# A change to a kernel

A Trainium2 kernel in raw Bass. Each change is traced through the code before it is run; then its result is given, and at the end why.

## The inputs

From the reference program:

~~~python
D_MODEL = 1024
BATCH = 1
SEQ = 512
DEPTH = 1
MLSTM_HEADS = 4
MLSTM_HEAD_DIM = D_MODEL // MLSTM_HEADS
MLSTM_WIDTH = MLSTM_HEADS * MLSTM_HEAD_DIM
MLSTM_CONV = 4
MLSTM_CHUNK = 128
ATTN_GROUPS = ((128, 1), (512, 4), (2048, 16))
ATTN_HEADS_PER_GROUP = 8
ATTN_HEAD_DIM = 64
ATTN_N_GROUPS = len(ATTN_GROUPS)
ATTN_HEADS = ATTN_N_GROUPS * ATTN_HEADS_PER_GROUP
ATTN_WIDTH = ATTN_HEADS * ATTN_HEAD_DIM
ATTN_OUT = ATTN_HEADS_PER_GROUP * ATTN_HEAD_DIM
ATTN_BLOCK = 128
N_BUCKETS = 32
MAX_DISTANCE = 2048
D_FF = -(-8 * D_MODEL // (3 * 256)) * 256
EPS = 1e-6
IN_SIZES = (MLSTM_WIDTH, MLSTM_WIDTH, MLSTM_WIDTH, 2 * MLSTM_HEADS, MLSTM_WIDTH,
            ATTN_WIDTH, ATTN_WIDTH, ATTN_WIDTH, 2 * D_MODEL)
IN_WIDTH = sum(IN_SIZES)
GLA_HEADS = 4
GLA_DK = 128
GLA_DV = 256
GLA_GATE_RANK = 16
GLA_TAU = 16.0
GLA_CHUNK = 64
NSA_HEADS = 8
NSA_GROUPS = 2
NSA_REP = NSA_HEADS // NSA_GROUPS
NSA_DH = 64
NSA_CMP_LEN = 32
NSA_CMP_STRIDE = 16
NSA_SLC_LEN = 64
def setup_inputs(seed=0):
    out = dict(first_inputs(seed))
    for name, value in second_inputs(seed + 1).items():
        if name != "x":
            out[name + "_2"] = value
    return out
def setup_inputs(seed=0):
    import zlib
    import numpy as np
    out = dict(_drawn_inputs(seed))
    spreads = {}
    factors = {'conv_b': 5.586, 'mlstm_norm_g': 4.632, 'nsa_cmp_pe_k_2': 29.98, 'norm_ffn_g': 3.435}
    for name, (base, spread) in spreads.items():
        noise = np.random.default_rng([zlib.crc32(name.encode()), seed]).standard_normal(out[name].shape)
        drawn = base * np.exp(spread * noise) if base else spread * noise
        out[name] = jnp.asarray(drawn.astype(out[name].dtype))
    for name, factor in factors.items():
        out[name] = (out[name] * factor).astype(out[name].dtype)
    return out
~~~

## The kernel

This version passes the check below. Parts that the changes do not touch are left out, as marked.

~~~python
import numpy as np
import concourse.bass as bass
from concourse import mybir
from contextlib import ExitStack
D = 1024
S = 512
DFF = 2816
NR = 3
NW = 3
FFN_PARTS = [(0, 8), (8, 16), (16, 22)]
EPS = 1e-6
NEG = -1e30
COLS = {}
_at = 0
for _name, _n in [("mix_g", 8), ("conv_w", 64), ("conv_b", 16), ("mnorm", 8), ("ffn_g", 8), ("final_g", 8),
                  ("pre2", 8), ("post2", 8), ("fpre2", 8), ("fpost2", 8), ("balpha", 4), ("glag", 2),
                  ("bif", 2), ("eps", 1), ("one", 1), ("nhalf", 4), ("pek", 32), ("pev", 32)]:
    COLS[_name] = _at
    _at += _n
NCOL = _at
CON = {}
_at = 0
# ... lines 23 to 26 left out
NCON = _at
def unit_order():
    u = []
    def add(name, j, k0=0, k=8):
        u.append((name, j, k0, k))
    def ffn(sfx):
        for a, b in FFN_PARTS:
            for t in range(a, b):
                add("gate" + sfx, t)
                add("up" + sfx, t)
            for j in range(8):
                add("down" + sfx, j, a, b - a)
    def head(h):
        for n in ("qm", "km", "vm"):
            for j in (0, 1):
                add(n, 2 * h + j)
    def pair(hp):
        for g in range(3):
            for n in ("qa", "ka", "va"):
                add(n, 4 * g + hp)
# ... lines 47 to 67 left out
    def ghead(h):
        for n, j in (("gv", 2 * h), ("gv", 2 * h + 1), ("gq", h), ("gk", h)):
            add(n, j)
# ... lines 71 to 89 left out
_MARKS = []
BUSY_DVE = ("qm", "km", "vm", "om", "qa", "ka", "va", "gb", "nq", "kc", "vc", "ks", "vs",
            "kw", "vw", "mg", "pg", "mn")
class Queue:
    def __init__(self, sem):
        self.sem, self.n, self.items, self.seen = sem, 0, [], {}
    def wait(self, *tokens):
        for t in tokens:
            if t is None:
                continue
            if isinstance(t, list):
                self.wait(*t)
                continue
            sem, v = t
            if self.seen.get(id(sem), 0) < v:
                self.seen[id(sem)] = v
                self.items.append((None, sem, v))
    def op(self, fn, *tokens):
        self.wait(*tokens)
        self.n += 1
        self.items.append((fn, self.sem, 1))
        return (self.sem, self.n)
    def quiet(self, fn, *tokens):
        self.wait(*tokens)
        self.items.append((fn, None, 0))
    def dma(self, fn, chan, *tokens):
        self.wait(*tokens)
        chan[1] += 16
        self.items.append((fn, chan[0], 16))
        return (chan[0], chan[1])
    def last(self):
        return (self.sem, self.n) if self.n else None
    def replay(self, eng):
        for fn, sem, v in self.items:
            if fn is None:
                eng.wait_ge(sem, v)
            elif sem == 'mark':
                _MARKS.append((fn, prev.ins.name))
            elif sem is None:
                prev = fn()
            else:
                prev = fn()
                prev.then_inc(sem, v)
def build(nc, xT_d, wst_d, con_d, col_d, relb_d, oh_d, wa2_d, w2_d, out_d, scr_d):
# ... lines 134 to 136 left out
    ALU = mybir.AluOpType
    ACT = mybir.ActivationFunctionType
    AX = mybir.AxisListType.X
    ctx = ExitStack()
    with ctx:
        def sb(name, shape, dt=f32):
            return ctx.enter_context(nc.sbuf_tensor(name, shape, dt))
        def sem(name):
            return ctx.enter_context(nc.semaphore(name))
        ARN = 20288
        XT = sb("XT", [128, 8, 512])
        HH = sb("HH", [128, 8, 512], r32)
        HL = sb("HL", [128, 8, 512], r32)
        AH = sb("AH", [128, 8, 512], r32)
        AL = sb("AL", [128, 8, 512], r32)
        RAW = sb("RAW", [128, NR, 1024])
        WH = sb("WH", [128, NW, 1024], r32)
        WL = sb("WL", [128, NW, 1024], r32)
        C = sb("C", [128, NCON])
        COL = sb("COL", [128, NCOL])
        AR = sb("AR", [128, ARN])
        PS = ctx.enter_context(nc.psum_tensor("PS", [128, 8, 512], f32))
        PE = Queue(sem("s_pe"))
        AC = Queue(sem("s_act"))
        DV = Queue(sem("s_dve"))
        GP = Queue(sem("s_pool"))
        SP = Queue(sem("s_sp"))
# ... lines 164 to 172 left out
        V, A, T, G = nc.vector, nc.scalar, nc.tensor, nc.gpsimd
        RB = sb("RB", [128, 512])[:, :]
        VT = sb("VT", [128, 512])
        GT = sb("GT", [128, 96])
        HX, AX_ = (HH, HL), (AH, AL)
        def f(ap):
            return ap.bitcast(f32)
        def col(name, j=0, p0=0, p1=128, n=1):
            return COL[p0:p1, COLS[name] + j:COLS[name] + j + n]
        def con(name, a=0, b=None, p0=0, p1=128):
            n = {"ident": 128, "big": 128, "mean": 128, "sel": 512, "ba": 512, "bc": 124, "m01": 124, "glam": 64}[name]
            return C[p0:p1, CON[name] + a:CON[name] + (n if b is None else b)]
        class Arena:
            def __init__(self, at):
                self.at = at
            def __call__(self, n):
                o = self.at
                self.at += n
                assert self.at <= ARN, self.at
                return AR[:, o:o + n]
        def ident(n=128):
            return con("ident", 0, n, 0, n)
        def act(out, in_, func, *tok, **kw):
            return AC.op(lambda: A.activation(out, in_, func, **kw), *tok)
        def acopy(out, in_, *tok, scale=1.0):
            return AC.op(lambda: A.activation(out, in_, ACT.Copy, scale=scale), *tok)
        def tt(out, a, b, op, *tok):
            return DV.op(lambda: V.tensor_tensor(out, a, b, op), *tok)
        def ts(out, a, s1, s2, op0, op1, *tok):
            return DV.op(lambda: V.tensor_scalar(out, a, s1, s2, op0, op1), *tok)
        def stt(out, a, s, b, op0, op1, *tok):
            return DV.op(lambda: V.scalar_tensor_tensor(out=out, in0=a, scalar=s, in1=b, op0=op0, op1=op1), *tok)
        def ptt(out, a, b, op, *tok):
            return GP.op(lambda: G.tensor_tensor(out, a, b, op), *tok)
        def vcopy(out, in_, *tok):
            return DV.op(lambda: V.tensor_copy(out, in_), *tok)
        def mm(out, l, r, start, stop, *tok, inc=False):
            fn = lambda: T.matmul(out, l, r, start=start, stop=stop)
            return PE.op(fn, *tok) if inc else PE.quiet(fn, *tok)
        def tp(out, in_, idn, *tok, inc=False):
            fn = lambda: T.transpose(out, in_, idn)
            return PE.op(fn, *tok) if inc else PE.quiet(fn, *tok)
        free = [None] * 8
        class Ring:
            def __init__(self, banks):
                self.banks, self.i = banks, 0
            def take(self):
                b = self.banks[self.i % len(self.banks)]
                self.i += 1
                return b, free[b]
        PR = Ring([0, 1])
        TR = Ring([5, 6])
        SB = [2, 3, 4]
        OB = 7
# ... lines 227 to 229 left out
        def raw_unit(i):
            return order[i][0] in ("w1k", "w1v")
# ... lines 232 to 264 left out
        def open_unit(key):
            i = started[0]
            started[0] += 1
            assert order[i] == key, (order[i], key)
            while len(split_done) < min(i + NW, len(order)) and len(split_done) - NW < len(used):
                split_next()
            return i
        class Filler:
            def __init__(self, gens, points):
                self.gens, self.total, self.points = list(gens), 4 * len(gens), points
                self.acc = self.done = 0
            def step(self):
                while self.gens:
                    try:
                        next(self.gens[0])
                        return
                    except StopIteration:
                        self.gens.pop(0)
            def __call__(self, w=1):
                self.acc += w * self.total / self.points
                while self.done < int(self.acc + 1e-6):
                    self.step()
                    self.done += 1
            def drain(self):
                while self.gens:
                    self.step()
                flush()
        last_unit = [None]
        pending = []
        hooks = []
        def flush():
            while pending:
                pending.pop(0)()
        def together(*gens):
            gens = list(gens)
            while gens:
                for g in list(gens):
                    try:
                        next(g)
                    except StopIteration:
                        gens.remove(g)
        def run(gen):
            try:
                while True:
                    next(gen)
            except StopIteration as e:
                return e.value
        def proj(*a):
            return run(gproj(*a))
        def gproj(name, j, X, xtok, k0=0, nk=8):
            i = open_unit((name, j, k0, nk))
            b, fr = PR.take()
            XH, XL = X
            PE.wait(fr, split_done[i])
            t = None
            for k in range(nk):
# ... lines 321 to 334 left out
        def split_from(bank_or_sb, XH, XL, j, *tok):
            th = acopy(XH[:, j, :], bank_or_sb, *tok)
            tl = tt(XL[:, j, :], bank_or_sb, f(XH[:, j, :]), ALU.subtract, th, *tok)
            return [th, tl]
        s_col = AC.dma(lambda: nc.scalar.dma_start(COL[:, :], col_d), d_col)
        s_c = AC.dma(lambda: nc.scalar.dma_start(C[:, :], con_d), d_con)
# ... lines 341 to 346 left out
        def mark(name):
            PE.items.append((name, 'mark', 0))
        def fence():
            F = [PE.last(), AC.last(), DV.last(), GP.last()]
            GP.wait(*F)
            AC.wait(*F)
            DV.wait(*F)
            return F
        class Stats:
            def __init__(self, sq, acc):
                self.sq, self.acc, self.n, self.last, self.t = sq, acc, 0, [None, None], None
            def add(self, src, *tok, scale=1.0):
                q = self.n % 2
                dst = self.acc if self.n == 0 else self.sq[q]
                t1 = act(dst, src, ACT.Square, *tok, self.last[q], scale=scale)
                self.t = t1 if self.n == 0 else ptt(self.acc, self.acc, dst, ALU.add, t1, self.t)
                self.last[q] = None if self.n == 0 else self.t
                self.n += 1
            def fold(self):
                b, fr = TR.take()
                return b, mm(PS[:, b, :], con("mean"), self.acc, True, True, self.t, fr, s_c, inc=True)
        RBT = [None]
        def rms(stats, dst=None, *tok):
            b, tm = stats.fold()
            tmp = stats.sq[0]
            tl = act(tmp, PS[:, b, :], ACT.Ln, tm, stats.last[0], bias=col("eps"))
            free[b] = tl
            d = RB if dst is None else dst
            te = act(d, tmp, ACT.Exp, tl, *tok, scale=-0.5)
            if dst is None:
                RBT[0] = te
            return te
        def power(dst, src, scale, *tok, n=1):
            t = GP.op(lambda: G.tensor_scalar(dst, src, scale, EPS, ALU.mult, ALU.add), *tok)
            return ptt(dst, dst, col("nhalf", 0, n=n), ALU.pow, t)
        def scaled(dst, b, t, *tok, p0=0, p1=128, scale=None):
            if scale is None:
                return tt(dst, PS[p0:p1, b, :], RB[p0:p1, :], ALU.mult, t, RBT[0], *tok)
            return stt(dst, PS[p0:p1, b, :], scale, RB[p0:p1, :], ALU.mult, ALU.mult, t, RBT[0], *tok)
        def operand(j, src, g, X, *tok):
            th = act(X[0][:, j, :], src, ACT.Copy, *tok, scale=g)
            tl = stt(X[1][:, j, :], src, g, f(X[0][:, j, :]), ALU.mult, ALU.subtract, th, *tok)
            return [th, tl]
        st0 = Stats([AR[:, 0:512], AR[:, 512:1024]], AR[:, 1024:1536])
        GG = COL[:, COLS["pre2"]:COLS["pre2"] + 8]
        AC.wait(s_col)
        DV.wait(s_col)
        GP.wait(s_col)
        tgg = tt(GG, COL[:, COLS["final_g"]:COLS["final_g"] + 8], COL[:, COLS["pre2"]:COLS["pre2"] + 8], ALU.mult)
        htok = []
        for j in range(8):
            htok.append(operand(j, XT[:, j, :], col("mix_g", j), HX, xtok[j]))
            st0.add(XT[:, j, :], xtok[j])
            if j in (1, 3):
                split_next()
        AC.wait(s_c)
        DV.wait(s_c)
        hooks.append(lambda: rms(st0))
        SLOT = [AR[:, 4608 * i:4608 * (i + 1)] for i in range(2)]
        ar = Arena(4608)
# ... lines 407 to 416 left out
        WT = ar(1280)
# ... lines 418 to 437 left out
            def end():
                mq[(h, name, j)] = conv_free[1] = stt(dst, th_, 1.0, yc, ALU.add, ALU.mult, t4, last_att.get(h - 2))
            pending.append(end)
            yield
        vt_free = [None]
        def to_tokens(src, dst3, tsrc, *tok):
            b, fr = TR.take()
            for t_ in range(4):
                x = tp(PS[:, b, t_ * 128:(t_ + 1) * 128], src[:, t_ * 128:(t_ + 1) * 128], ident(), tsrc, fr,
                       inc=(t_ == 3))
            free[b] = vcopy(dst3, PS[:, b, :].rearrange("p (t e) -> p t e", t=4), x, *tok)
            return x, free[b]
        def vproj(h, j):
            b, t = yield from gproj("vm", 2 * h + j, HX, htok)
            t1 = scaled(yf, b, t, vt_free[0])
            free[b] = t1
            def end():
                x, y = to_tokens(yf, hv[h % 2].rearrange("p (t e) -> p t e", t=4)[:, :, j * 128:(j + 1) * 128], t1,
                                 last_att.get(h - 2))
                vt_free[0] = x
                mq[(h, "vm", j)] = y
            pending.append(end)
            yield
        def sig_tile(done, dst, b, t, *tok):
            t0 = scaled(dst, b, t, *tok)
            free[b] = t0
            t1 = act(dst, dst, ACT.Tanh, t0, scale=0.5)
            pending.append(lambda: done(ts(dst, dst, 0.5, 0.5, ALU.mult, ALU.add, t1)))
        so_free = [None, None]
        def oproj(h, j):
            b, t = yield from gproj("om", 2 * h + j, HX, htok)
            sig_tile(lambda x: mq.update({(h, "om", j): x}), so[:, j * 512:(j + 1) * 512], b, t, so_free[j])
            yield
        def head_units(h):
            return ([conv("qm", h, j) for j in (0, 1)] + [conv("km", h, j) for j in (0, 1)] +
                    [vproj(h, j) for j in (0, 1)])
# ... lines 474 to 476 left out
        ptmp = xc[:, 0:512]
        def pair_units(hp, tmp, tmpfree):
            sl = SLOT[hp % 2]
            def one(g, kind):
                b, t = yield from gproj(("qa", "ka", "va")[kind], 4 * g + hp, HX, htok)
                o = (3 * g + kind) * 512
                gone = pair_last.get(hp - 2)
                if kind < 2:
                    tk = scaled(sl[:, o:o + 512], b, t, gone, scale=0.125 if kind == 0 else None)
                    free[b] = tk
                else:
                    t1 = scaled(tmp, b, t, tmpfree[0])
                    free[b] = t1
                    def end():
                        x, tk = to_tokens(tmp, sl[:, o:o + 512].rearrange("p (t e) -> p t e", t=4), t1, gone)
                        tmpfree[0] = x
                        pair_tok[hp].append(tk)
                    pending.append(end)
                if kind < 2:
                    pair_tok.setdefault(hp, []).append(tk)
                yield
            return [one(g, k) for g in range(3) for k in range(3)]
        hu = head_units(0)
        together(hu[0], hu[1])
        b, t = proj("if", 0, HX, htok)
        r = [x[0:4, :] for x in g4]
        t1 = scaled(r[0], b, t, p0=0, p1=4)
        t2 = scaled(r[1], b, t, p0=32, p1=36)
        free[b] = t2
        t1 = ts(r[0], r[0], col("bif", 0, 0, 4), None, ALU.add, ALU.bypass, t1)
        t2 = ts(r[1], r[1], col("bif", 1, 0, 4), None, ALU.add, ALU.bypass, t2)
        t3 = stt(r[2], r[1], -1.0, r[1], ALU.mult, ALU.max, t2)
        t4 = act(r[2], r[2], ACT.Exp, t3, scale=-1.0)
        t5 = act(r[2], r[2], ACT.Ln, t4, bias=col("one", 0, 0, 4))
        t6 = stt(r[1], r[1], 0.0, r[2], ALU.min, ALU.subtract, t5, t2)
        t7 = DV.op(lambda: V.memset(r[3], 1.0))
        t8 = DV.op(lambda: V.tensor_tensor_scan(r[2], r[3], r[1], 0.0, ALU.mult, ALU.add), t6, t7)
        t9 = tt(r[0], r[0], r[2], ALU.subtract, t8)
        t10 = DV.op(lambda: V.tensor_tensor_scan(r[1], r[3], r[0], 0.0, ALU.mult, ALU.max), t9)
        t11 = tt(r[2], r[2], r[1], ALU.add, t10)
        t12 = act(r[2], r[2], ACT.Exp, t11, scale=-1.0)
        tM = t10
        tone = [DV.op(lambda i=i: V.memset(hv[i][:, :].rearrange("p (t e) -> p t e", t=4)[:, :, 256:257], 1.0))
                for i in range(2)][-1]
        for u in hu[2:]:
            run(u)
        flush()
        b, fr = TR.take()
        for s in range(4):
            tp(PS[:, b, 4 * s:4 * s + 4], r[0][:, s * 128:(s + 1) * 128], ident(4), t9, fr)
            tc = tp(PS[:, b, 16 + 4 * s:20 + 4 * s], r[2][:, s * 128:(s + 1) * 128], ident(4), t12, inc=(s == 3))
        tcol = vcopy(acol, PS[:, b, 0:16], tc)
        tcol = vcopy(ecol, PS[:, b, 16:32], tc)
        free[b] = tcol
        ar = Arena(0)
        SP.wait(GP.last(), AC.last(), DV.last())
        DV.wait(GP.last())
        tab, oh, vecs = ar(24), ar(1920), ar(1920)
        t0 = SP.dma(lambda: nc.sync.dma_start(tab[0:32, :], relb_d), d_vec)
        t0 = SP.dma(lambda: nc.sync.dma_start(oh[0:33, :], oh_d), d_vec)
        t1 = DV.op(lambda: V.memset(tab[32:33, :], NEG))
# ... lines 538 to 557 left out
        for h in range(4):
# ... lines 559 to 569 left out
            for s in range(4):
# ... lines 571 to 576 left out
                E = Et[s % 2]
# ... lines 578 to 598 left out
            def normed(i, tp_):
                hmv = hm[:, i * 256:(i + 1) * 256]
                return ts(hmv, hmv, stat[:, 32 + 2 * i:33 + 2 * i], rs[:, i:i + 1], ALU.subtract, ALU.mult, tp_)
# ... lines 602 to 647 left out
        F = fence()
        SP.wait(*F)
        mark("mlstm")
        ar = Arena(9216)
        MG = ar(4096)
        MG3 = MG.rearrange("p (j t) -> p j t", j=8)
        BI = [ar(1280), ar(1280)]
        SS = [ar(1280), ar(1280)]
        PT = ar(1280)
# ... lines 657 to 660 left out
        def load_bias(h):
            t = BI[h % 2]
            SP.wait(bias_free[h - 2])
            for g in (1, 2):
                src = bass.AP(scr_d.tensor, scr_d.offset + (g * 24 + g * 8 + h) * 640, [[1, 128], [1, 512]])
                SP.dma(lambda g=g, src=src: nc.sync.dma_start(t[:, (g - 1) * 512:g * 512], src), d_bias[h % 2])
            src0 = bass.AP(scr_d.tensor, scr_d.offset + h * 640, [[1, 128], [1, 256]])
            bias_tok[h] = SP.dma(lambda: nc.sync.dma_start(t[:, 1024:1280], src0), d_bias[h % 2])
        load_bias(0)
        load_bias(1)
        def rev(ap, start, n, outer=None):
            dims = [list(ap.ap[0])] + ([list(outer)] if outer else []) + [[-1, n]]
            return bass.AP(ap.tensor, ap.offset + start, dims)
# ... lines 674 to 691 left out
        def att_a(it):
# ... lines 693 to 696 left out
            W = 128 * (n + 1)
# ... lines 698 to 706 left out
        def att_s(it, toks):
# ... lines 708 to 710 left out
            W = 128 * (n + 1)
# ... lines 712 to 724 left out
            N = 2 * W + W0
            t3 = DV.op(lambda: V.tensor_reduce(nm, Sx[:, 0:N], AX, ALU.max, negate=True), t1, t2, sc_free[par])
            t4 = AC.op(lambda: A.activation(Sx[:, 0:N], Sx[:, 0:N], ACT.Exp, bias=nm, accum_out=l), t3)
            return t4, (par, N, l)
        def transposes(Sx, nblk, tS, filler, first):
            out = []
            m = 0
# ... lines 732 to 744 left out
        LAST_N = 1
        ORD_N = (3, 0, 2, 1)
        def att_b(it, tS, info, fill, softmax):
            hp, i, n = it
            par, N, l = info
# ... lines 750 to 768 left out
            return t, t2, nxt
        def run_pair(hp, units):
            items = [(hp, i, n) for i in (0, 1) for n in ORD_N]
            fill = Filler(units, 26)
# ... lines 773 to 795 left out
        def gbu(j):
            b, t = yield from gproj("gb", j, HX, htok)
            sig_tile(lambda x: gtok.__setitem__(j, x), gb3[:, j, :], b, t, pair_last[2])
            yield
        run_pair(3, [gbu(j) for j in range(8)])
        mark("attn1")
        mt = []
# ... lines 803 to 810 left out
        nst = Stats([SS[0][:, 0:512], SS[0][:, 512:1024]], SS[1][:, 0:512])
        GP.wait(DV.last(), AC.last(), PE.last())
        htok = []
        for j in range(8):
# ... lines 815 to 817 left out
            xtok.append(t1)
            htok.append(operand(j, XT[:, j, :], col("ffn_g", j), AX_, t1, pb_done))
            nst.add(XT[:, j, :], t1)
        out_done = last_unit[0]
        hooks.append(lambda: rms(nst, None, DV.last()))
        mark("pb/out")
        def ffn(sfx, X, Y, htok, ar, dst3, dtok, accumulate, ydone, finished):
            sg = [ar(512), ar(512)]
            sr = [ar(512), ar(512)]
            pf = [ar(512), ar(512)]
            sgf, srf, pff = [None, None], [None, None], [None, None]
            down_done = ydone
            out = list(dtok)
            for a, e in FFN_PARTS:
                tk = []
                def gate(t_):
                    q = t_ % 2
                    b, t = yield from gproj("gate" + sfx, t_, X, htok)
                    t1 = scaled(sg[q], b, t, sgf[q])
                    free[b] = t1
                    t2 = act(sg[q], sg[q], ACT.Silu, t1)
                    sgf[q] = srf[q] = ptt(sr[q], sg[q], RB, ALU.mult, t2, RBT[0], pff[q])
                    yield
                def up(t_):
                    q = t_ % 2
                    b, t = yield from gproj("up" + sfx, t_, X, htok)
                    t2 = tt(pf[q], sr[q], PS[:, b, :], ALU.mult, t, srf[q], pff[q])
                    free[b] = t2
                    t3 = split_from(pf[q], Y[0], Y[1], t_ - a, t2, down_done)
                    pff[q] = t3
                    tk.append(t3)
                    yield
                for t_ in range(a, e):
                    if t_ == 0:
                        together(gate(t_), up(t_))
                    else:
                        run(gate(t_))
                        run(up(t_))
                up_done = last_unit[0]
                for j in range(8):
                    b, t = proj("down" + sfx, j, Y, tk, a, e - a)
                    if accumulate or a > 0:
                        out[j] = tt(dst3[:, j, :], dst3[:, j, :], PS[:, b, :], ALU.add, t, out[j])
                    else:
                        out[j] = vcopy(dst3[:, j, :], PS[:, b, :], t)
                    free[b] = out[j]
                    if e == 22:
                        finished(j, out[j], up_done)
                down_done = last_unit[0]
            return out
        arF = Arena(0)
        nst1 = Stats([arF(512), arF(512)], arF(512))
        nst2 = Stats([arF(512), arF(512)], arF(512))
        R1 = VT[:, :]
        htok2 = []
        fence()
        def end1(j, t, up_done):
            htok2.append(operand(j, XT[:, j, :], GG[:, j:j + 1], AX_, t, up_done, tgg))
            nst1.add(XT[:, j, :], t)
            nst2.add(XT[:, j, :], t, scale=col("final_g", j))
        xtok = ffn("", AX_, HX, htok, arF, XT, xtok, True, out_done, end1)
        def two_norms():
            t1 = rms(nst1, R1, DV.last())
            b, tm = nst2.fold()
            t2 = tt(nst2.sq[0], PS[:, b, :], R1, ALU.mult, tm, t1, nst2.last[0])
            free[b] = t2
            t2 = tt(nst2.sq[0], nst2.sq[0], R1, ALU.mult, t2)
            t3 = act(nst2.sq[1], nst2.sq[0], ACT.Ln, t2, nst2.last[1], bias=col("eps"))
            t3 = act(nst2.sq[1], nst2.sq[1], ACT.Exp, t3, scale=-0.5)
            RBT[0] = tt(RB, nst2.sq[1], R1, ALU.mult, t3, GP.last())
        hooks.append(two_norms)
        htok = htok2
        down_done = last_unit[0]
        F = fence()
        SP.wait(*F)
        mark("norms2")
        ar = Arena(0)
        EB, ENB, EKD = [ar(512), ar(512)], [ar(512), ar(512)], [ar(512), ar(512)]
        BLK = [AR[:, 0:992], AR[:, 1024:2016]]
        NQ = [ar(512) for _ in range(4)]
        NKC, NVC, NKS, NKW, NVS, NVW = [ar(512) for _ in range(6)]
# ... lines 899 to 915 left out
        CM = sb("CM", [128, 128])
# ... lines 917 to 929 left out
        XO = AX_
# ... lines 931 to 936 left out
            def end():
                b, fr = TR.take()
                for n in range(4):
                    t = tp(PS[:, b, 24 * n:24 * n + 24], gts[0:24, n * 128:(n + 1) * 128], ident(24), t2, fr,
                           inc=(n == 3))
                small["g"] = ts(GT[:, :], PS[:, b, 0:96], 0.5, 0.5, ALU.mult, ALU.add, t)
                free[b] = small["g"]
                kd_free[0] = t
# ... lines 945 to 982 left out
                def end():
                    x, gq[(h, 2)] = to_tokens(kd, kdt[h % 2].rearrange("p (t e) -> p t e", t=4), t2, g_last[h - 2])
                    kd_free[0] = x
# ... lines 986 to 991 left out
                def end():
                    x, gq[(h, 3 + j)] = to_tokens(vtm, gv[h % 2].rearrange("p (t e) -> p t e", t=4)
                                                  [:, :, j * 128:(j + 1) * 128], t1, g_last[h - 2])
                    vt_free[0] = x
# ... lines 996 to 999 left out
        def gla_r(h, j):
            b, t = yield from gproj("gr", 2 * h + j, XO, htok)
            rj = rr[:, j * 512:(j + 1) * 512]
            t0_ = scaled(rj, b, t, r_free[j])
            free[b] = t0_
            t1 = act(th2, rj, ACT.Tanh, t0_, th_free[0], scale=0.5)
            def end():
                gq[(h, "r", j)] = th_free[0] = stt(rj, th2, 1.0, rj, ALU.add, ALU.mult, t1)
            pending.append(end)
            yield
        ntok = {}
        def nsa_unit(name, i):
            b, t = yield from gproj(name, i, XO, htok)
            if name == "nq":
                ntok[("nq", i)] = free[b] = scaled(NQ[i], b, t, scale=0.125)
            elif name in ("vs", "vw"):
                t1 = scaled(vtm, b, t, vt_free[0])
                free[b] = t1
                def end():
                    x, ntok[name] = to_tokens(vtm, {"vs": NVS, "vw": NVW}[name].rearrange("p (t e) -> p t e", t=4), t1)
                    vt_free[0] = x
                pending.append(end)
            else:
                ntok[name] = free[b] = scaled({"kc": NKC, "vc": NVC, "ks": NKS, "kw": NKW}[name], b, t)
            yield
        def compress_blocks(c):
            src, pe_ = ((NKC, "pek"), (NVC, "pev"))[c]
            win = bass.AP(src.tensor, src.offset, [list(src.ap[0]), [1, 32], [16, 31]])
            pex = COL[:, COLS[pe_]:COLS[pe_] + 32]
            peb = bass.AP(pex.tensor, pex.offset, [list(pex.ap[0]), [1, 32], [0, 31]])
            ntok[("blk", c)] = tt(BLK[c].rearrange("p (l n) -> p l n", l=32), win, peb, ALU.add,
                                  ntok[("kc", "vc")[c]], gq[(3, 0)], gq[(3, 1)], gq[(3, "k")])
            return
            yield
        def compress_1(c):
            b, fr = PR.take()
            for m in range(4):
                i = open_unit((("w1k", "w1v")[c], m, 0, 8))
                for l in range(8):
                    L = 8 * m + l
                    t = mm(PS[:, b, 0:31], RAW[:, i % NR, l * 128:(l + 1) * 128], BLK[c][:, 31 * L:31 * L + 31],
                           L == 0, L == 31, split_done[i], ntok[("blk", c)], fr, inc=(l == 7))
                used[i] = t
                load_more()
                yield
            h_, x_ = hid[:, 32 * c:32 * c + 31], th3[:, 32 * c:32 * c + 31]
            t2 = act(x_, PS[:, b, 0:31], ACT.Tanh, t, scale=0.5)
            t3 = ts(x_, x_, 0.5, 0.5, ALU.mult, ALU.add, t2)
            free[b] = ntok[("hid", c)] = tt(h_, x_, PS[:, b, 0:31], ALU.mult, t3)
        def compress_2(c):
            h_ = hid[:, 32 * c:32 * c + 31]
            b, fr = TR.take()
            if c == 0:
                t = mm(PS[:, b, 0:31], w2s[:, 0:128], h_, True, True, ntok[("hid", 0)], tw2, fr, inc=True)
                ntok["kcT"] = free[b] = vcopy(kcT[:, 0:31], PS[:, b, 0:31], t)
            else:
                t = mm(PS[0:31, b, 0:128], h_, w2s[:, 128:256], True, True, ntok[("hid", 1)], tw2, fr, inc=True)
                ntok["vcs"] = free[b] = vcopy(vcs[0:31, :], PS[0:31, b, 0:128], t)
            return
            yield
        def gla_units(h):
            return [gla_unit(h, 2), gla_unit(h, 3), gla_unit(h, 0), gla_unit(h, 1)]
        gu = gla_units(0)
        together(small_unit(), gu[0])
        together(gu[1], decays(0))
        for u in gu[2:]:
            run(u)
        flush()
        for j in range(8):
            xtok[j] = stt(XT[:, j, :], XT[:, j, :], col("final_g", j), R1, ALU.mult, ALU.mult, xtok[j], htok2[j],
                          nst1.t, nst2.t)
        att_free = [t_at0]
        st_free = [None, None]
        on_free = [None]
        yg_tok = [None] * 8
        yf_free = [None]
        glam = con("glam").bitcast(i32)
        for h in range(4):
            units = [gla_r(h, j) for j in (0, 1)]
            if h < 3:
                units += [decays(h + 1)] + gla_units(h + 1)
            else:
                units += [nsa_unit("kc", 0), nsa_unit("vc", 0), compress_blocks(0), compress_blocks(1),
                          compress_1(0)]
                units += [nsa_unit("nq", i) for i in range(4)] + [compress_1(1), compress_2(0)]
                units += [nsa_unit(n, 0) for n in ("ks", "kw", "vs", "vw")] + [compress_2(1)]
            fill = Filler(units, 18)
            q_, k_, kt_, v_ = qe[h % 2], ke[h % 2], kdt[h % 2], gv[h % 2]
            v3 = v_.rearrange("p (t e) -> p t e", t=4)
            b = SB[0]
            for n in range(8):
                pb, T_ = 64 * (n % 2), n // 2
                t = mm(PS[pb:pb + 64, b, T_ * 64:T_ * 64 + 64], k_[:, n * 64:n * 64 + 64], q_[:, n * 64:n * 64 + 64],
                       True, True, gq[(h, 0)], gq[(h, 1)], free[b], inc=(n == 7))
            mask3 = bass.AP(glam.tensor, glam.offset, [list(glam.ap[0]), [0, 4], [1, 64]])
# ... lines 1095 to 1099 left out
            for T_ in range(4):
                ob = (OB, SB[0])[T_ % 2]
                up_ = {}
                for n in (2 * T_, 2 * T_ + 1):
# ... lines 1104 to 1106 left out
                    ub = SB[1 + n % 2]
                    up_[n] = (ub, mm(PS[:, ub, 0:256], kt_[pb:pb + 64, T_ * 128:(T_ + 1) * 128], v3[pb:pb + 64, T_, :],
                                     True, True, gq[(h, 2)], gq[(h, 3)], gq[(h, 4)], free[ub], inc=True))
                fill(1 if T_ else 2)
                for n in (2 * T_, 2 * T_ + 1):
                    pb = 64 * (n % 2)
                    t = mm(PS[pb:pb + 64, ob, 0:256], attn[pb:pb + 64, T_ * 64:T_ * 64 + 64], v3[pb:pb + 64, T_, :],
                           True, n == 0, ta, free[ob], inc=True)
                    if n > 0:
                        t = mm(PS[pb:pb + 64, ob, 0:256], q_[:, n * 64:n * 64 + 64], St[(n - 1) % 2], False, True,
                               tst, inc=True)
                        st_free[(n - 1) % 2] = t
                    if n < 7:
# ... lines 1120 to 1125 left out
                        free[ub] = tst
                    fill()
                ss, rs = gst[:, T_:T_ + 1], gst[:, 8 + T_:9 + T_]
                onv = on[:, T_ * 256:(T_ + 1) * 256]
                t1 = AC.op(lambda onv=onv, ss=ss, ob=ob: A.activation(onv, PS[:, ob, 0:256], ACT.Square, accum_out=ss),
                           t, on_free[0])
                t2 = power(rs, ss, 1.0 / 256, t1)
                t3 = ts(onv, PS[:, ob, 0:256], rs, 0.5, ALU.mult, ALU.mult, t2)
                free[ob] = t3
            g_last[h] = t
            att_free[0] = t
            fill(2)
            for j in (0, 1):
                b, fr = TR.take()
                for t_ in range(4):
                    t = tp(PS[:, b, t_ * 128:(t_ + 1) * 128], on[:, t_ * 256 + j * 128:t_ * 256 + j * 128 + 128],
                           ident(), t3, fr, inc=(t_ == 3))
                t4 = stt(yf, PS[:, b, :], col("glag", j), rr[:, j * 512:(j + 1) * 512], ALU.mult, ALU.mult, t,
                         gq[(h, "r", j)], yf_free[0])
                free[b] = t4
# ... lines 1146 to 1153 left out
        F = fence()
        tkc, tvc, tg2 = ntok["kcT"], ntok["vcs"], small["g"]
        ar = Arena(0)
        yb = ar(2048)
        st = ar(32)
        ar = Arena(nsa_at)
        MGN = ar(8192)
        MG3 = MGN[:, 0:4096].rearrange("p (j t) -> p j t", j=8)
        SN3 = MGN[:, 4096:8192].rearrange("p (j t) -> p j t", j=8)
        SS = [ar(1056), ar(1056)]
        PT = ar(1280)
# ... lines 1165 to 1170 left out
        SGT = VT[:, :]
        comp_done = None
        def merge_units(j):
            def a():
                b, t = yield from gproj("mg", j, XO, htok)
                sig_tile(lambda x: sgt_free.__setitem__(0, x), SGT, b, t, sgt_free[0], xtok[7])
                yield
            def c():
                b, t = yield from gproj("pg", j, HX, yg_tok)
                mtok[j] = tt(MG3[:, j, :], SGT, PS[:, b, :], ALU.mult, t, sgt_free[0])
                free[b] = mtok[j]
                sgt_free[0] = mtok[j]
                yield
            def d():
                b, t = yield from gproj("mn", j, XO, htok)
                sig_tile(lambda x: stok.__setitem__(j, x), SN3[:, j, :], b, t)
                yield
            return [a(), c(), d()]
        fill = []
        for j in range(8):
            fill += merge_units(j)
        def nsa_a(it):
            h, n = it
            par = ORD_N.index(n) % 2
            i = h % 4
            p = slice(64 * (h // 4), 64 * (h // 4) + 64)
            W = 128 * (n + 1)
            qv = NQ[i][p, n * 128:(n + 1) * 128]
            ta_ = mm(PS[:, SB[0], 0:W], qv, NKS[p, 0:W], True, True, ntok[("nq", i)], ntok["ks"], free[SB[0]], inc=True)
            tb_ = mm(PS[:, SB[1], 0:W], qv, NKW[p, 0:W], True, True, ntok["kw"], free[SB[1]], inc=True)
            tc_ = mm(PS[:, SB[2], 0:31], qv, kcT[p, 0:31], True, True, tkc, free[SB[2]], inc=True)
            return lambda: nsa_s(it, tb_, tc_)
        def nsa_s(it, tb_, tc_):
            h, n = it
            par = ORD_N.index(n) % 2
            W = 128 * (n + 1)
# ... lines 1207 to 1225 left out
        def nsa_b(it, tS, info, fill, softmax):
# ... lines 1227 to 1229 left out
            W = 128 * (n + 1)
# ... lines 1231 to 1259 left out
        fill = Filler(fill, 3 * len(items))
# ... lines 1261 to 1279 left out
        mt = []
# ... lines 1281 to 1286 left out
        pn_done = last_unit[0]
        def post(name, src3, stats, ar, then, both=()):
            te = rms(stats, R1, DV.last(), GP.last())
            tmp = [ar(512), ar(512)]
            last = [None, None]
            for j in range(9):
                if j < 8:
                    t = stt(tmp[j % 2], src3[:, j, :], col(name, j), R1, ALU.mult, ALU.mult, te, last[j % 2])
                if j:
                    then(j - 1, last[(j - 1) % 2])
                if j < 8:
                    add = tt if j in both else ptt
                    last[j % 2] = add(XT[:, j, :], XT[:, j, :], tmp[j % 2], ALU.add, t, xtok[j])
        ar = Arena(0)
        ost = Stats([ar(512), ar(512)], ar(512))
        F = [PE.last()]
        ar = Arena(nsa_at + 8192)
        ptm = ar
        nst = Stats([ar(512), ar(512)], ar(512))
        OT = MG3
        otok = []
        ost.last = [F, F]
        AC.wait(F)
        GP.wait(F)
        for j in range(8):
            b, t = proj("out2", j, AX_, mt)
            free[b] = acopy(OT[:, j, :], PS[:, b, :], t, mt[7])
            otok.append(free[b])
            ost.add(OT[:, j, :], free[b])
        out2_done = last_unit[0]
        htok = []
        def then2(j, t):
            htok.append(operand(j, XT[:, j, :], col("fpre2", j), HX, t, pn_done))
            nst.add(XT[:, j, :], t)
            xtok[j] = t
        post("post2", OT, ost, ptm, then2)
        hooks.append(lambda: rms(nst, None, DV.last(), GP.last()))
        mark("pn,out2,post")
        ar = Arena(0)
        OT = ar(4096).rearrange("p (j t) -> p j t", j=8)
        fst = Stats([ar(512), ar(512)], ar(512))
        def end2(j, t, up_done):
            fst.add(OT[:, j, :], t)
        ffn("2", HX, AX_, htok, ar, OT, [None] * 8, False, out2_done, end2)
        mark("ffn2")
        def store(j, t):
            q, e = ((SP, nc.sync), (AC, nc.scalar))[j % 2]
            store.t.append(q.dma(lambda: e.dma_start(out_d[:, j, :], XT[:, j, :]), d_out[j % 2], t))
        store.t = []
        post("fpost2", OT, fst, ar, store, (2, 5, 7))
        SP.wait(store.t[-2], store.t[-1])
        assert len(used) == len(order)
        block = ctx.enter_context(nc.Block())
        @block.sync
        def _(eng):
            SP.replay(eng)
        @block.scalar
        def _(eng):
            AC.replay(eng)
        @block.gpsimd
        def _(eng):
            GP.replay(eng)
        @block.vector
        def _(eng):
            DV.replay(eng)
        @block.tensor
        def _(eng):
            PE.replay(eng)
def constant_tables():
    con = np.zeros((128, NCON), np.float32)
# ... lines 1357 to 1424 left out
    def put(name, vec):
        v = vec.reshape(-1, 128).T
        c[:, COLS[name]:COLS[name] + v.shape[1]] = v
# ... lines 1428 to 1451 left out
def kernel(**inputs):
# ... lines 1453 to 1455 left out
    con, oh = constant_tables()
# ... lines 1457 to 1473 left out
    aps = [nc.dram_tensor(n, arrays[n].shape, f32, kind="ExternalInput").ap()
           for n in ("xT", "wst", "con", "col", "relb", "oh", "wa2", "w2")]
    out = nc.dram_tensor("out", (128, 8, 512), f32, kind="ExternalOutput").ap()
    scr = nc.dram_tensor("scr", (3, 24, 640), f32, kind="Internal").ap()
# ... lines 1478 to 1482 left out
~~~

## The check

Each version is built for the chip and then run in the instruction-level simulator with its race detector on. The run must end, and the outputs must be finite and agree with the reference within bounds. A version can fail by a data race, a semaphore race, a deadlock, NaN or inf, wrong values, a read of memory that it has not written, or a refusal by the build. The simulator fills memory that was never written with NaN and refuses most reads of bytes that still belong to an earlier tile.

## Change 1, to the kernel above

~~~diff
--- before.py
+++ after.py
@@ -174,6 +174,7 @@
         RB = sb("RB", [128, 512])[:, :]
         VT = sb("VT", [128, 512])
         GT = sb("GT", [128, 96])
+        RC = sb("RC", [128, 16])
         HX, AX_ = (HH, HL), (AH, AL)
         def f(ap):
             return ap.bitcast(f32)
@@ -354,25 +355,42 @@
             return F
         class Stats:
             def __init__(self, sq, acc):
-                self.sq, self.acc, self.n, self.last, self.t = sq, acc, 0, [None, None], None
+                self.sq, self.acc, self.n, self.last, self.t, self.rest = sq, acc, 0, [None, None], None, None
             def add(self, src, *tok, scale=1.0):
                 q = self.n % 2
                 dst = self.acc if self.n == 0 else self.sq[q]
                 t1 = act(dst, src, ACT.Square, *tok, self.last[q], scale=scale)
-                self.t = t1 if self.n == 0 else ptt(self.acc, self.acc, dst, ALU.add, t1, self.t)
-                self.last[q] = None if self.n == 0 else self.t
+                if self.n == 7:
+                    self.rest = (dst, t1)
+                else:
+                    self.t = t1 if self.n == 0 else ptt(self.acc, self.acc, dst, ALU.add, t1, self.t)
+                    self.last[q] = None if self.n == 0 else self.t
                 self.n += 1
+                return t1
             def fold(self):
                 b, fr = TR.take()
-                return b, mm(PS[:, b, :], con("mean"), self.acc, True, True, self.t, fr, s_c, inc=True)
+                for q in range(4):
+                    mm(PS[:, b, q:q + 1], self.acc[:, q * 128:(q + 1) * 128], con("mean", 0, 1), True, False,
+                       self.t, fr, s_c)
+                    t = mm(PS[:, b, q:q + 1], self.rest[0][:, q * 128:(q + 1) * 128], con("mean", 0, 1), False, True,
+                           self.rest[1], inc=(q == 3))
+                return b, t
         RBT = [None]
+        def broadcast(dst, c, *tok, gone=None):
+            b, fr = TR.take()
+            for q in range(4):
+                x = c[:, q:q + 1]
+                x = bass.AP(x.tensor, x.offset, [list(x.ap[0]), [0, 128]])
+                t = mm(PS[:, b, q * 128:(q + 1) * 128], x, ident(), True, True, *tok, fr, s_c, inc=(q == 3))
+            free[b] = acopy(dst, PS[:, b, :], t, gone)
+            return free[b]
+        def inverse_root(c, src, *tok):
+            t = ts(c, src, EPS, None, ALU.add, ALU.bypass, *tok)
+            return t, ptt(c, c, col("nhalf", 0, n=4), ALU.pow, t)
         def rms(stats, dst=None, *tok):
             b, tm = stats.fold()
-            tmp = stats.sq[0]
-            tl = act(tmp, PS[:, b, :], ACT.Ln, tm, stats.last[0], bias=col("eps"))
-            free[b] = tl
-            d = RB if dst is None else dst
-            te = act(d, tmp, ACT.Exp, tl, *tok, scale=-0.5)
+            free[b], t = inverse_root(RC[:, 0:4], PS[:, b, 0:4], tm, PE.last())
+            te = broadcast(RB if dst is None else dst, RC[:, 0:4], t, gone=list(tok))
             if dst is None:
                 RBT[0] = te
             return te
@@ -498,29 +516,35 @@
             return [one(g, k) for g in range(3) for k in range(3)]
         hu = head_units(0)
         together(hu[0], hu[1])
-        b, t = proj("if", 0, HX, htok)
+        b_if, t_if = proj("if", 0, HX, htok)
         r = [x[0:4, :] for x in g4]
-        t1 = scaled(r[0], b, t, p0=0, p1=4)
-        t2 = scaled(r[1], b, t, p0=32, p1=36)
-        free[b] = t2
-        t1 = ts(r[0], r[0], col("bif", 0, 0, 4), None, ALU.add, ALU.bypass, t1)
-        t2 = ts(r[1], r[1], col("bif", 1, 0, 4), None, ALU.add, ALU.bypass, t2)
-        t3 = stt(r[2], r[1], -1.0, r[1], ALU.mult, ALU.max, t2)
-        t4 = act(r[2], r[2], ACT.Exp, t3, scale=-1.0)
-        t5 = act(r[2], r[2], ACT.Ln, t4, bias=col("one", 0, 0, 4))
-        t6 = stt(r[1], r[1], 0.0, r[2], ALU.min, ALU.subtract, t5, t2)
-        t7 = DV.op(lambda: V.memset(r[3], 1.0))
-        t8 = DV.op(lambda: V.tensor_tensor_scan(r[2], r[3], r[1], 0.0, ALU.mult, ALU.add), t6, t7)
-        t9 = tt(r[0], r[0], r[2], ALU.subtract, t8)
-        t10 = DV.op(lambda: V.tensor_tensor_scan(r[1], r[3], r[0], 0.0, ALU.mult, ALU.max), t9)
-        t11 = tt(r[2], r[2], r[1], ALU.add, t10)
-        t12 = act(r[2], r[2], ACT.Exp, t11, scale=-1.0)
-        tM = t10
+        gtk = {}
+        def gates(b, t):
+            t1 = scaled(r[0], b, t, p0=0, p1=4)
+            t2 = scaled(r[1], b, t, p0=32, p1=36)
+            free[b] = t2
+            t1 = ts(r[0], r[0], col("bif", 0, 0, 4), None, ALU.add, ALU.bypass, t1)
+            t2 = ts(r[1], r[1], col("bif", 1, 0, 4), None, ALU.add, ALU.bypass, t2)
+            t3 = stt(r[2], r[1], -1.0, r[1], ALU.mult, ALU.max, t2)
+            t4 = act(r[2], r[2], ACT.Exp, t3, scale=-1.0)
+            t5 = act(r[2], r[2], ACT.Ln, t4, bias=col("one", 0, 0, 4))
+            t7 = DV.op(lambda: V.memset(r[3], 1.0))
+            yield
+            yield
+            yield
+            t6 = stt(r[1], r[1], 0.0, r[2], ALU.min, ALU.subtract, t5, t2)
+            t8 = DV.op(lambda: V.tensor_tensor_scan(r[2], r[3], r[1], 0.0, ALU.mult, ALU.add), t6, t7)
+            gtk["a"] = tt(r[0], r[0], r[2], ALU.subtract, t8)
+            gtk["M"] = DV.op(lambda: V.tensor_tensor_scan(r[1], r[3], r[0], 0.0, ALU.mult, ALU.max), gtk["a"])
+            t11 = tt(r[2], r[2], r[1], ALU.add, gtk["M"])
+            gtk["e"] = act(r[2], r[2], ACT.Exp, t11, scale=-1.0)
         tone = [DV.op(lambda i=i: V.memset(hv[i][:, :].rearrange("p (t e) -> p t e", t=4)[:, :, 256:257], 1.0))
                 for i in range(2)][-1]
-        for u in hu[2:]:
+        together(gates(b_if, t_if), hu[2])
+        for u in hu[3:]:
             run(u)
         flush()
+        t9, tM, t12 = gtk["a"], gtk["M"], gtk["e"]
         b, fr = TR.take()
         for s in range(4):
             tp(PS[:, b, 4 * s:4 * s + 4], r[0][:, s * 128:(s + 1) * 128], ident(4), t9, fr)
@@ -821,7 +845,7 @@
         out_done = last_unit[0]
         hooks.append(lambda: rms(nst, None, DV.last()))
         mark("pb/out")
-        def ffn(sfx, X, Y, htok, ar, dst3, dtok, accumulate, ydone, finished):
+        def ffn(sfx, X, Y, htok, ar, dst3, dtok, accumulate, ydone, finished, first=None):
             sg = [ar(512), ar(512)]
             sr = [ar(512), ar(512)]
             pf = [ar(512), ar(512)]
@@ -849,7 +873,7 @@
                     yield
                 for t_ in range(a, e):
                     if t_ == 0:
-                        together(gate(t_), up(t_))
+                        together(*([first] if first else []), gate(t_), up(t_))
                     else:
                         run(gate(t_))
                         run(up(t_))
@@ -869,22 +893,26 @@
         nst1 = Stats([arF(512), arF(512)], arF(512))
         nst2 = Stats([arF(512), arF(512)], arF(512))
         R1 = VT[:, :]
-        htok2 = []
+        htok2, sqt = [], []
         fence()
         def end1(j, t, up_done):
             htok2.append(operand(j, XT[:, j, :], GG[:, j:j + 1], AX_, t, up_done, tgg))
             nst1.add(XT[:, j, :], t)
-            nst2.add(XT[:, j, :], t, scale=col("final_g", j))
+            sqt.append(nst2.add(XT[:, j, :], t, scale=col("final_g", j)))
         xtok = ffn("", AX_, HX, htok, arF, XT, xtok, True, out_done, end1)
         def two_norms():
-            t1 = rms(nst1, R1, DV.last())
+            r1, r2, r12 = RC[:, 0:4], RC[:, 4:8], RC[:, 8:12]
+            b, tm = nst1.fold()
+            free[b], t1 = inverse_root(r1, PS[:, b, 0:4], tm)
             b, tm = nst2.fold()
-            t2 = tt(nst2.sq[0], PS[:, b, :], R1, ALU.mult, tm, t1, nst2.last[0])
-            free[b] = t2
-            t2 = tt(nst2.sq[0], nst2.sq[0], R1, ALU.mult, t2)
-            t3 = act(nst2.sq[1], nst2.sq[0], ACT.Ln, t2, nst2.last[1], bias=col("eps"))
-            t3 = act(nst2.sq[1], nst2.sq[1], ACT.Exp, t3, scale=-0.5)
-            RBT[0] = tt(RB, nst2.sq[1], R1, ALU.mult, t3, GP.last())
+            t = tt(r2, PS[:, b, 0:4], r1, ALU.mult, tm, t1)
+            free[b] = t
+            t = tt(r2, r2, r1, ALU.mult, t)
+            t = inverse_root(r2, r2, t)[1]
+            t = tt(r12, r1, r2, ALU.mult, t)
+            RBT[0] = broadcast(RB, r12, t, gone=[DV.last(), GP.last()])
+            r1t[0] = broadcast(R1, r1, t1)
+        r1t = [None]
         hooks.append(two_norms)
         htok = htok2
         down_done = last_unit[0]
@@ -1067,7 +1095,7 @@
         flush()
         for j in range(8):
             xtok[j] = stt(XT[:, j, :], XT[:, j, :], col("final_g", j), R1, ALU.mult, ALU.mult, xtok[j], htok2[j],
-                          nst1.t, nst2.t)
+                          r1t[0], sqt[j])
         att_free = [t_at0]
         st_free = [None, None]
         on_free = [None]
@@ -1083,7 +1111,7 @@
                           compress_1(0)]
                 units += [nsa_unit("nq", i) for i in range(4)] + [compress_1(1), compress_2(0)]
                 units += [nsa_unit(n, 0) for n in ("ks", "kw", "vs", "vw")] + [compress_2(1)]
-            fill = Filler(units, 18)
+            fill = Filler(units, 19)
             q_, k_, kt_, v_ = qe[h % 2], ke[h % 2], kdt[h % 2], gv[h % 2]
             v3 = v_.rearrange("p (t e) -> p t e", t=4)
             b = SB[0]
@@ -1108,6 +1136,8 @@
                     up_[n] = (ub, mm(PS[:, ub, 0:256], kt_[pb:pb + 64, T_ * 128:(T_ + 1) * 128], v3[pb:pb + 64, T_, :],
                                      True, True, gq[(h, 2)], gq[(h, 3)], gq[(h, 4)], free[ub], inc=True))
                 fill(1 if T_ else 2)
+                if T_:
+                    scale_o()
                 for n in (2 * T_, 2 * T_ + 1):
                     pb = 64 * (n % 2)
                     t = mm(PS[pb:pb + 64, ob, 0:256], attn[pb:pb + 64, T_ * 64:T_ * 64 + 64], v3[pb:pb + 64, T_, :],
@@ -1130,11 +1160,13 @@
                 t1 = AC.op(lambda onv=onv, ss=ss, ob=ob: A.activation(onv, PS[:, ob, 0:256], ACT.Square, accum_out=ss),
                            t, on_free[0])
                 t2 = power(rs, ss, 1.0 / 256, t1)
-                t3 = ts(onv, PS[:, ob, 0:256], rs, 0.5, ALU.mult, ALU.mult, t2)
-                free[ob] = t3
+                def scale_o(onv=onv, ob=ob, rs=rs, t2=t2):
+                    free[ob] = ts(onv, PS[:, ob, 0:256], rs, 0.5, ALU.mult, ALU.mult, t2)
+                    return free[ob]
             g_last[h] = t
             att_free[0] = t
-            fill(2)
+            t3 = scale_o()
+            fill(3)
             for j in (0, 1):
                 b, fr = TR.take()
                 for t_ in range(4):
@@ -1302,7 +1334,6 @@
         F = [PE.last()]
         ar = Arena(nsa_at + 8192)
         ptm = ar
-        nst = Stats([ar(512), ar(512)], ar(512))
         OT = MG3
         otok = []
         ost.last = [F, F]
@@ -1310,24 +1341,32 @@
         GP.wait(F)
         for j in range(8):
             b, t = proj("out2", j, AX_, mt)
-            free[b] = acopy(OT[:, j, :], PS[:, b, :], t, mt[7])
-            otok.append(free[b])
-            ost.add(OT[:, j, :], free[b])
+            otok.append(vcopy(OT[:, j, :], PS[:, b, :], t, mt[7]))
+            free[b] = [otok[j], ost.add(PS[:, b, :], t)]
         out2_done = last_unit[0]
-        htok = []
+        htok, sqt = [], []
         def then2(j, t):
             htok.append(operand(j, XT[:, j, :], col("fpre2", j), HX, t, pn_done))
-            nst.add(XT[:, j, :], t)
+            sqt.append(act(SN3[:, j, :], XT[:, j, :], ACT.Square, t))
             xtok[j] = t
         post("post2", OT, ost, ptm, then2)
-        hooks.append(lambda: rms(nst, None, DV.last(), GP.last()))
+        def squares():
+            b, fr = TR.take()
+            for j in range(8):
+                for q in range(4):
+                    t = mm(PS[:, b, q:q + 1], SN3[:, j, q * 128:(q + 1) * 128], con("mean", 0, 1), j == 0, j == 7,
+                           sqt[j], fr, inc=(j == 7 and q == 3))
+                if j % 2 and j < 7:
+                    yield
+            free[b], t = inverse_root(RC[:, 0:4], PS[:, b, 0:4], t)
+            RBT[0] = broadcast(RB, RC[:, 0:4], t, gone=[DV.last(), GP.last()])
         mark("pn,out2,post")
         ar = Arena(0)
         OT = ar(4096).rearrange("p (j t) -> p j t", j=8)
         fst = Stats([ar(512), ar(512)], ar(512))
         def end2(j, t, up_done):
             fst.add(OT[:, j, :], t)
-        ffn("2", HX, AX_, htok, ar, OT, [None] * 8, False, out2_done, end2)
+        ffn("2", HX, AX_, htok, ar, OT, [None] * 8, False, out2_done, end2, squares())
         mark("ffn2")
         def store(j, t):
             q, e = ((SP, nc.sync), (AC, nc.scalar))[j % 2]
~~~

### Trace

1. Hunks, in order.
 - New SBUF tensor `RC` [128,16].
 - `Stats.add` keeps the eighth square apart in `rest` and returns `t1`. `fold` makes four [128,1] columns in one TR bank. New `broadcast` and `inverse_root`; `rms` rewritten.
 - Gate arithmetic becomes generator `gates`, run beside `hu[2]`.
 - `ffn` takes `first`.
 - `two_norms` works on columns of `RC`; `r1t` and `sqt` replace `nst1.t`, `nst2.t`.
 - GLA: `Filler` 19, deferred `scale_o`, `fill(3)`.
 - out2: `vcopy` and a Square both read `PS[:, b, :]`; squares go to `SN3`; generator `squares()` sums them in one TR bank.

2. `Stats.add`. n=0 writes `acc`; n=1..6 alternate `sq[1]`, `sq[0]` and are added on Pool; n=7 has q=1, writes `sq[1]` after `self.last[1]` (the Pool add of n=5), and stores `rest`. No later `add` touches `sq[1]`. `fold` waits `self.t` (n=6) and `rest[1]`, so both operands are complete.

3. `fold` accumulation. For q=0: start=True into column 0, then start=False into column 0. Then q=1 starts column 1. The Trainium skill (PSUM page) says a start clears the written-bits over the whole 2 KiB bank in the written quadrants, and leaves data. Does q=1's start harm column 0? Column 0 already has both terms when its bit is cleared, and nothing adds to it again. The order start/add inside each q closes this.

4. `broadcast`. The stationary operand is `c[:, q:q+1]` with a free step of 0 and count 128; moving is `ident()`. Output [m,n] = sum over k of c[k]·I[k,n] = c[n], written to columns 128q..128q+127. Each group is one matmul, so cleared bits cost nothing. `acopy` waits the last matmul and `gone`. `RC` is legal for Pool, being SBUF; only `ts` on VectorE reads PSUM in `inverse_root`.

5. Reuse of `RC[:, 0:4]`. The next `ts` waits `tm`, a matmul later on PE than the previous broadcast's reads; matmuls complete in program order per the skill's TensorE page. In `two_norms`, r2 and r12 occupy 4:8 and 8:12, each step passing its token. TR banks go 5,6,5,6 relative to the start, with `free[b]` set before each reuse by `inverse_root`, the first `tt`, and `broadcast`. Ordered.

6. `gates`. `together(gates(b_if, t_if), hu[2])` steps `gates` first, so `free[b] = t2` is recorded before `hu[2]` takes a PR bank. After three yields the scans follow, and `gtk` is full before `t9, tM, t12 = ...` because `together` drains both. The body of `conv` is left out, but `r` lies in `g4`, as before.

7. XT rescale. Readers of `XT[:, j, :]` on ScalarE are `operand`'s copy, nst1's square, then nst2's; `sqt[j]` is the last one on the same semaphore, so its count covers all three. `r1t[0]` covers R1. The removed Pool tokens guarded only the accumulators, whose PE reads precede the `RBT[0]` that later writers wait for through `scaled`.

8. `scale_o`. T_=0 defines it for bank OB; T_=1 calls that one after `fill`, before SB[0]'s own matmuls; T_=2 calls T_=1's, then uses OB, whose `free[OB]` was set at T_=1. After the loop `t3 = scale_o()` closes T_=3, freeing SB[0] before the next head takes it; its VectorE token covers the earlier three. Defaults bind `ob`, `rs`, `t2`. Closed.

9. out2. `vcopy(OT[:, j, :], PS[:, b, :], t, mt[7])` runs on VectorE; `ost.add(PS[:, b, :], t)` runs on ScalarE. Both wait for `t`, neither for the other; for j=1 the square waits only `last[1]`, here F. Both read all 128 partitions of one bank. The skill's PSUM page says such a read pair on one bank and quadrant raises `PSUM_COLLISION` if simultaneous. The old code had ScalarE alone read the bank. Whether the check's detector reports a read against a read is not shown. This stays open as a possible bank conflict. Data order is sound: `free[b]` lists both readers, and `post` takes `DV.last()`, so OT is written before `stt` reads it.

10. `SN3` writes: `act(SN3[:, j, :], XT[:, j, :], ACT.Square, t)` comes after `post`'s adds, hence after the out2 projections and the `mt` they consumed. The removed `nst` moves `ptm` down to nsa_at+8192, just past MGN; no live tile of this phase is overlapped.

11. `squares()` timing. It yields at j=1, 3, 5 and finishes on its fourth step. `together` steps it before `gate` and `up`. The yields of `gproj` are left out; `Filler`'s `4 * len(gens)` suggests four steps per unit, which would set `RBT[0]` just before `gate` calls `scaled`. No finding rests on this.

12. `squares()` arithmetic: is accumulation preserved? The loop is j outside, q inside, with `j == 0` as start and one column per q in one bank.
 - j=0,q=0: start; column 0 holds a0, its bit set.
 - j=0,q=1: start; the whole bank's bits are cleared, column 0's included; column 1 is set.
 - j=0,q=2 and q=3: the same; after them only column 3's bit is set.
 - j=1,q=0: start=False; column 0's bit is clear, so it overwrites a0 with the j=1 term and sets the bit. Columns 1 and 2 likewise. Column 3 adds.
 - j=4: all four bits are set, all add. j=7: the same, then `inverse_root`.
 So columns 0, 1, 2 sum j=1..7 and lose j=0; column 3 is whole. Interleaved gate and up matmuls use PR banks 0 and 1, so they do not alter these bits. Unlike step 3, groups are open together here.

13. Effect. For tokens 0..383 the mean square lacks 128 of 1024 features, about an eighth, so RB is about 7% too large. RB enters `scaled(sg[q], ...)` before `ACT.Silu` and again in `sr`. The final post-norm cancels a common factor but not the change in Silu's argument. All values stay finite: the remaining sum is positive and EPS is added.

14. Weighing. By the PSUM page's rule the lost j=0 term is certain on every schedule, since PE issues in program order. The ScalarE/VectorE read pair of step 9 comes earlier but is only possible, and depends on read pairs being reported. No wait cycle, unwritten read or illegal operand was found. The forecast is finite but wrong values from `squares()`, with a bank conflict as second choice.

Verdict before the run: it gives wrong values (chance of passing: 9 in 100).

### Result

The version failed with a data race.

~~~text
PsumBankConflict: PSUM bank conflict (core 0): DVE READ(PS) and the earlier Activation READ(PS) both use PSUM bank 0, partitions 0-31, and nothing orders them: the earlier instruction is Activation instruction #770 and engine DVE is only synchronized with Activation instructions through #769.
Prior Instruction I-2758 : ACT Activation wait:S[s_pe]>=861 out=[dt.float32@AR_set+1024:[[20288, 128], [1, 512]]] in=[dt.float32@PS_set:[[4096, 128], [1, 512]], 0, 1, 0] func=ActivationFunctionType.Square  update:S[s_act]++1
Current Instruction I-7011 : DVE TensorCopy wait:S[s_dve]>=1527 out=[dt.float32@AR_set+8192:[[20288, 128], [1, 512]]] in=[dt.float32@PS_set:[[4096, 128], [1, 512]]]  update:S[s_dve]++1
~~~

## Trying a fix

Step 9 found this: bank 0, Activation #770 is `ost.add` (I-2758), and I-7011 is the `vcopy`, ordered only through #769. A repair can order the two reads; a token on the square does so. Step 12's lost terms in `squares()` are mended too.

~~~diff
--- before.py
+++ after.py
@@ -1343,5 +1343,5 @@
             b, t = proj("out2", j, AX_, mt)
             otok.append(vcopy(OT[:, j, :], PS[:, b, :], t, mt[7]))
-            free[b] = [otok[j], ost.add(PS[:, b, :], t)]
+            free[b] = [otok[j], ost.add(PS[:, b, :], t, otok[j])]
         out2_done = last_unit[0]
         htok, sqt = [], []
@@ -1353,9 +1353,9 @@
         def squares():
             b, fr = TR.take()
-            for j in range(8):
-                for q in range(4):
+            for q in range(4):
+                for j in range(8):
                     t = mm(PS[:, b, q:q + 1], SN3[:, j, q * 128:(q + 1) * 128], con("mean", 0, 1), j == 0, j == 7,
                            sqt[j], fr, inc=(j == 7 and q == 3))
-                if j % 2 and j < 7:
+                if q < 3:
                     yield
             free[b], t = inverse_root(RC[:, 0:4], PS[:, b, 0:4], t)
~~~

The square now waits for the copy of its own bank, and `free[b]` still holds both readers. In `squares()` each column finishes before the next start clears the bits, as in `fold`, and three yields remain. All squares are queued before these matmuls, so the longer wait closes no cycle. What remains is whether `RBT[0]` is set before `gate` scales, which rests on left-out yields, and an ordering hidden behind the stop. Chance of passing: 86 in 100.

The patched version passed the check.

The run confirms the order: the Square takes `otok[j]`, so the two readers of each out2 bank no longer overlap. That is the order needed, and it gives up their overlap. No run tested the `squares()` hunk alone, so it is not proven by itself; with q outside, column 0 waits for `sqt[7]` before column 1 starts, so summing tile by tile is given up. The patched version was not run on a chip.

## Why change 1 failed

Two engines that read one PSUM bank and partition group must be ordered, as the message states. Before the change ScalarE alone read the bank: `acopy` evacuated it and the square read `OT`. Afterwards `free[b]` joined the two readers only for the bank's next user.

A chip would likely be harmed too: the Trainium skill's PSUM page says ScalarE-read with VectorE-read on one bank and quadrant raised `PSUM_COLLISION` on 20/20 executes, with mostly wrong data for the readers. The pair itself was not run on a chip.

The trace in hindsight. Step 9 found the pair and then left it open: "Whether the check's detector reports a read against a read is not shown." The PSUM page it cited counts reads against reads, and the check lists a data race as a failure, so the unordered pair should have been ranked as a fault. Step 14 called it "only possible", yet the missing wait is fixed in the code for every schedule, and out2 precedes `squares()`.

Steps 12 and 13 describe a second fault, which the failing run did not reach. By the PSUM page's zero-region rule the arithmetic holds. The patched version does not have it: each column takes all eight terms before the next column's start clears the bits.

Step 7 is wrong that the removed Pool tokens "guarded only the accumulators". They followed the squares and so also ordered the reads of `XT`; `sqt[j]` now does that.

To carry over. When a change lets two engines use one PSUM bank in the same 32-partition quadrant, even if both only read and even at different columns, check that a wait, direct or through other instructions, orders one access after the other; a shared producer token and a joint `free[b]` do not order two reads of one bank.
